# A change to a kernel

A Trainium2 kernel in Tile. Each change is traced through the code before it is run; then its result is given, and at the end why.

## The inputs

From the reference program:

~~~python
D_MODEL = 2048
BATCH = 1
SEQ = 256
DEPTH = 1
ATTN_WIDTH = D_MODEL // 2
CONV_WIDTH = D_MODEL - ATTN_WIDTH
HEAD_DIM = 128
N_HEADS = ATTN_WIDTH // HEAD_DIM
IN_COLS = 3 * ATTN_WIDTH + 2 * CONV_WIDTH
BLOCK = 256
TOP_BLOCKS = 3
Q_CHUNK = 16
CONV_K = 31
N_BUCKETS = 32
MAX_DISTANCE = 128
N_GROUPS = 4
EXPERTS_PER_GROUP = 8
N_EXPERTS = N_GROUPS * EXPERTS_PER_GROUP
EXPERT_TOP_K = 2
D_EXPERT = 256
PLE_DIM = 256
ALPHA = (2 * DEPTH) ** 0.25
BETA = (8 * DEPTH) ** -0.25
LN_EPS = 1e-5
kernel_name = "hymba_moba_conformer_hmoe_deepnorm"
_drawn_inputs = setup_inputs
def setup_inputs(seed: int = 0) -> dict:
    key = jax.random.key(seed)
    ks = jax.random.split(key, 24)
    f32 = jnp.float32
    nrm = lambda k, shape, s: jax.random.normal(k, shape, f32) * s
    return {
        "x": nrm(ks[0], (BATCH, SEQ, D_MODEL), 1.0),
        "p": nrm(ks[1], (DEPTH, BATCH, SEQ, PLE_DIM), 1.0),
        "w_in": nrm(ks[2], (DEPTH, D_MODEL, IN_COLS), D_MODEL ** -0.5),
        "conv_w": nrm(ks[3], (DEPTH, CONV_K, CONV_WIDTH), CONV_K ** -0.5),
        "conv_b": nrm(ks[4], (DEPTH, CONV_WIDTH), 0.02),
        "conv_ln_g": 1.0 + nrm(ks[5], (DEPTH, CONV_WIDTH), 0.02),
        "conv_ln_b": nrm(ks[6], (DEPTH, CONV_WIDTH), 0.02),
        "w_out": nrm(ks[7], (DEPTH, ATTN_WIDTH + CONV_WIDTH, D_MODEL), BETA * D_MODEL ** -0.5),
        "rel_bias": nrm(ks[8], (N_BUCKETS, N_HEADS), 0.5),
        "ln1_g": 1.0 + nrm(ks[9], (DEPTH, D_MODEL), 0.02),
        "ln1_b": nrm(ks[10], (DEPTH, D_MODEL), 0.02),
        "router_g_w": nrm(ks[11], (DEPTH, D_MODEL, N_GROUPS), D_MODEL ** -0.5),
        "router_g_b": nrm(ks[12], (DEPTH, N_GROUPS), 0.01),
        "router_e_w": nrm(ks[13], (DEPTH, D_MODEL, N_EXPERTS), D_MODEL ** -0.5),
        "router_e_b": nrm(ks[14], (DEPTH, N_EXPERTS), 0.01),
        "expert_w_gu": nrm(ks[15], (DEPTH, N_EXPERTS, D_MODEL, 2 * D_EXPERT), D_MODEL ** -0.5),
        "expert_w_down": nrm(ks[16], (DEPTH, N_EXPERTS, D_EXPERT, D_MODEL), BETA * D_EXPERT ** -0.5),
        "ln2_g": 1.0 + nrm(ks[17], (DEPTH, D_MODEL), 0.02),
        "ln2_b": nrm(ks[18], (DEPTH, D_MODEL), 0.02),
        "ple_w": nrm(ks[19], (DEPTH, PLE_DIM, D_MODEL), 0.5 * PLE_DIM ** -0.5),
        "ple_gate_w": nrm(ks[20], (DEPTH, D_MODEL, D_MODEL), D_MODEL ** -0.5),
    }
def setup_inputs(seed=0):
    import zlib
    import numpy as np
    out = dict(_drawn_inputs(seed))
    spreads = {}
    factors = {'conv_b': 3.532,
     'conv_ln_g': 6.003,
     'conv_ln_b': 5.896,
     'router_g_b': 6.491,
     'router_e_b': 5.383,
     'ln2_g': 2.909,
     'ln2_b': 2.928}
    for name, (base, spread) in spreads.items():
        noise = np.random.default_rng([zlib.crc32(name.encode()), seed]).standard_normal(out[name].shape)
        drawn = base * np.exp(spread * noise) if base else spread * noise
        out[name] = __import__('jax').numpy.asarray(drawn.astype(out[name].dtype))
    for name, factor in factors.items():
        out[name] = (out[name] * factor).astype(out[name].dtype)
    return out
~~~

## The kernel

This version passes the check below. Parts that the changes do not touch are left out, as marked.

~~~python
# ... lines 1 to 4 stand in the diff
from concourse import mybir
from concourse._compat import with_exitstack
F32 = mybir.dt.float32
F32R = mybir.dt.float32r
I32 = mybir.dt.int32
AF = mybir.ActivationFunctionType
ALU = mybir.AluOpType
AX = mybir.AxisListType
SP = mybir.EngineType.SP
P = 128
T = 256
NT = 2
D = 2048
KT = D // P
NH = 8
CT = 8
CONV_K = 31
NE = 32
EPG = 8
NG = 4
CH = 512
NCH = D // CH
NB = 32
EPS = 1e-5
# ... lines 29 to 43 stand in the diff
    me = NB // 2
    nf = np.maximum(n, me).astype(np.float32)
    large = me + (np.log(nf / np.float32(me)) / np.log(128 / me) * (NB - me)).astype(np.int32)
    large = np.minimum(large, NB - 1)
    return np.where(n < me, n, large)
def _constants():
    cols, where = [], {}
    def put(name, a):
# ... lines 52 to 56 left out
    put("ident", np.eye(P))
    put("ones", np.ones((P, P)))
    put("tri", (p[:, None] < p[None, :]).astype(np.float32))
    put("st64", (p[:, None] % 64 == np.arange(64)[None]).astype(np.float32))
    put("st32", (p[:, None] % 32 == np.arange(32)[None]).astype(np.float32))
    put("iota", np.tile(np.arange(P), (P, 1)))
    put("descg", np.tile(NG - np.arange(NG), (P, 1)))
    put("desce", np.tile(NE - np.arange(NE), (P, 1)))
    e = np.arange(NE)
    st = np.isin(e, STATIC)
    kmul = np.where(st, 0, NE)
    kadd = np.where(st, -1 - e, NE - 1 - e)
    put("kmul", np.tile(kmul, (P, 1)))
    put("kadd", np.tile(kadd, (P, 1)))
# ... lines 71 to 77 left out
    oh = np.zeros((NB + 1, 384), np.float32)
    oh[_t5_bucket(dist), i] = (dist >= 0)
    oh[NB] = dist < 0
# ... lines 81 to 84 left out
_SMALLS = (("convw", CT * CONV_K), ("convb", CT), ("clng", CT), ("clnb", CT), ("relb", NH),
           ("rw", KT * 36), ("rb", 36), ("g1c", KT), ("b1c", KT), ("pT", 2 * T))
_SW, _o = {}, 0
for _n, _s in _SMALLS:
    _SW[_n] = (_o, _s)
    _o += _s
_SN = _o
_SE = _SW["rw"][0]
_RN = _SW["pT"][0] - _SE
@with_exitstack
def tile_trunk(ctx, tc, xT, x, smalls, consts, win_m, win_v, wout, lnrows,
               gu, dn, plew, wgate, out):
    nc = tc.nc
    PE, ACT, DVE, POOL = nc.tensor, nc.scalar, nc.vector, nc.gpsimd
    @contextmanager
    def later(off):
        p = tc.cur_priority
# ... lines 102 to 107 stand in the diff
    dram = ctx.enter_context(tc.tile_pool(name="dram", bufs=1, space=bass.MemoryType.DRAM))
    wsp = ctx.enter_context(tc.tile_pool(name="ws", bufs=WSB))
    rp = ctx.enter_context(tc.tile_pool(name="rp", bufs=1, side="right"))
    NC1 = _CE
    cst = base.tile([P, NC1], F32, name="cst")
    z = [base.tile([P, D], F32, name=f"z{t}") for t in range(NT)]
    epsc = base.tile([P, 1], F32, name="epsc")
    DVE.memset(epsc, EPS)
    stM, stA, stB = ExitStack(), ExitStack(), ExitStack()
    mp = stM.enter_context(tc.tile_pool(name="mp", bufs=1, side="right"))
    ap = stA.enter_context(tc.tile_pool(name="ap", bufs=1))
    cst2 = ap.tile([P, _CONST.shape[1] - NC1], F32, name="cst2")
    sml = ap.tile([P, _SE], F32, name="sml")
    def C(name):
        o, n = _CW[name]
        return cst[:, o:o + n] if o < NC1 else cst2[:, o - NC1:o - NC1 + n]
# ... lines 124 to 126 left out
    def pst(shape, name, tag):
        return ps.tile(shape, F32, tag=tag, bufs={"g": 4, "d": 2, "x": 2}[tag], name=name)
    def load(src, name):
        t = ringp.tile([P, D], F32, tag="ring", name=name)
        nc.sync.dma_start(t, src)
        return t
    def split(src, h, l):
        ACT.copy(h, src)
        DVE.tensor_tensor(l, src, h.bitcast(F32), op=ALU.subtract)
    def wsplit(src, name):
        h = wsp.tile([P, CH], F32R, tag="wh", name=f"{name}h")
        l = wsp.tile([P, CH], F32R, tag="wl", name=f"{name}l")
        split(src, h, l)
        return h, l
    def mm3(o, lh, ll, rh, rl, start, stop):
        PE.matmul(o, lh, rh, start=start, stop=False)
        PE.matmul(o, lh, rl, start=False, stop=False)
        PE.matmul(o, ll, rh, start=False, stop=stop)
    def rstd_of(var, r, tmp):
        ACT.activation(r, var, AF.Sqrt, bias=epsc, scale=1.0)
        DVE.reciprocal(r, r)
        DVE.tensor_scalar(tmp, var, EPS, None, op0=ALU.add)
        DVE.tensor_tensor(tmp, tmp, r, op=ALU.mult)
        DVE.tensor_tensor(tmp, tmp, r, op=ALU.mult)
        DVE.tensor_scalar(tmp, tmp, -0.5, 1.5, op0=ALU.mult, op1=ALU.add)
        DVE.tensor_tensor(r, r, tmp, op=ALU.mult)
    wa0 = load(win_m[24], "wa0")
    xstage = [ringp.tile([P, D], F32, tag="ring", name=f"xT{i}") for i in range(2)]
# ... lines 155 to 230 left out
    def conv_norm():
# ... lines 232 to 244 left out
        for c in range(CT):
            DVE.tensor_tensor(yall[:, c], yall[:, c], crs, op=ALU.mult)
            cs = ap.tile([P, T], F32, tag="sg", bufs=2, name=f"cs{c}")
# ... lines 248 to 250 left out
    for h in range(NH):
# ... lines 252 to 259 left out
        qT = ap.tile([P, T], F32, tag="qT", bufs=2, name=f"qT{h}")
        kT = ap.tile([P, T], F32, tag="kT", bufs=2, name=f"kT{h}")
        ACT.copy(qT, pq)
        ACT.copy(kT, pk)
        s = pst([P, CH], f"s{h}", "x")
        PE.matmul(s[:, 0:P], qT[:, 0:P], kT[:, 0:P], start=True, stop=True)
        PE.matmul(s[:, P:P + T], qT[:, P:T], kT, start=True, stop=True)
        pr = ap.tile([P, 3 * P], F32, tag="pr", bufs=2, name=f"pr{h}")
        DVE.scalar_tensor_tensor(pr[:, 0:P], s[:, 0:P], SCALE, biasn[:, h, P:T], op0=ALU.mult, op1=ALU.add)
        DVE.scalar_tensor_tensor(pr[:, P:], s[:, P:P + T], SCALE, biasn[:, h], op0=ALU.mult, op1=ALU.add)
        nm = ap.tile([P, 2], F32, tag="nm", bufs=2, name=f"nm{h}")
        DVE.tensor_reduce(nm[:, 0:1], pr[:, 0:P], axis=AX.X, op=ALU.max, negate=True)
        DVE.tensor_reduce(nm[:, 1:2], pr[:, P:], axis=AX.X, op=ALU.max, negate=True)
# ... lines 273 to 279 stand in the diff
        tp = pst([P, CH], f"tp{h}", "x")
        for i in range(3):
            PE.transpose(tp[:, i * P:(i + 1) * P], pr[:, i * P:(i + 1) * P], C("ident"))
        pt = ap.tile([P, 3 * P], F32, tag="pt", bufs=2, name=f"pt{h}")
        ACT.copy(pt, tp[:, :3 * P])
        av = pst([P, CH], f"av{h}", "d")[:, :T]
        hs = slice(h * P, (h + 1) * P)
        PE.matmul(av, v[0][:, hs], pt[:, 0:T], start=True, stop=False)
# ... lines 288 to 293 stand in the diff
        o, n = _SW[name]
        return rw[:, o - _SE:o - _SE + n]
    lng = bp.tile([P, D], F32, name="lng")
    lnb = bp.tile([P, D], F32, name="lnb")
    st1 = [bp.tile([P, NCH, 6], F32, name=f"st1{t}") for t in range(NT)]
    def stats(zt, st, c):
        DVE.bn_stats(st[:, c], zt[:, c * CH:(c + 1) * CH])
    def router_setup():
# ... lines 302 to 312 stand in the diff
        gbp = pst([P, 2, 36], "gbp", "x")
        PE.matmul(gbp[:, 0], C("ones"), gbs[:, 0], start=True, stop=True)
        PE.matmul(gbp[:, 1], C("ones"), gbs[:, 1], start=True, stop=False)
        PE.matmul(gbp[:, 1], C("ones")[0:1], R_("rb")[0:1], start=False, stop=True)
        gb = bp.tile([P, 2, 36], F32, name="gb")
        ACT.copy(gb, gbp)
        return gW, gb
    lgp = pst([P, CH], "lgp", "g")[:, :T]
    for c in range(NCH):
        o = [pst([P, CH], f"po{c}{t}", "g") for t in range(NT)]
        for gi, g in enumerate((2, 3, 0, 1)):
            w = load(wout[c, g], f"wo{c}{g}")
            for k in range(4):
                kt = g * 4 + k
                wh, wl = wsplit(w[:, k * CH:(k + 1) * CH], f"wso{c}{kt}")
                for t in range(NT):
                    ts_ = slice(t * P, (t + 1) * P)
                    mm3(o[t], mixh[kt][:, ts_], mixl[kt][:, ts_], wh, wl,
                        gi == 0 and k == 0, gi == 3 and k == 3)
        if c == 0:
            gW, gb = router_setup()
        zT = bp.tile([P, 4, T], F32, tag="zT", bufs=2, name=f"zT{c}")
        for t in range(NT):
            cs = slice(c * CH, (c + 1) * CH)
            DVE.scalar_tensor_tensor(z[t][:, cs], z[t][:, cs], ALPHA, o[t], op0=ALU.mult, op1=ALU.add)
            stats(z[t], st1[t], c)
            tp = pst([P, 4, P], f"zp{t}{c}", "x")
            for k in range(4):
                kt = c * 4 + k
                PE.transpose(tp[:, k], z[t][:, kt * P:(kt + 1) * P], C("ident"))
            ACT.copy(zT[:, :, t * P:(t + 1) * P], tp)
        for k in range(4):
            kt = c * 4 + k
# ... lines 346 to 515 stand in the diff
            gs = [gu[i, g] for g in range(4)]
            ds_ = [dn[i, k] for k in range(2)]
        else:
            e = nc.values_load(order[0:1, i:i + 1], engines=[SP], min_val=0, max_val=NE - 1,
                               skip_runtime_bounds_check_because="an expert's index from a permutation")
            gs = [gu[bass.ds(e, 1), g].rearrange("o p f -> (o p) f") for g in range(4)]
            ds_ = [dn[bass.ds(e, 1), k].rearrange("o p f -> (o p) f") for k in range(2)]
        return f"{kind[0]}{i}", gs, ds_
    def activate(nat, w, name):
        at = rp.tile([P, T], F32, tag="at", bufs=2, name=f"at{name}")
# ... lines 526 to 578 stand in the diff
                    poss[:, t, r0:r0 + G].unsqueeze(2).to_broadcast([P, G, M]), op=ALU.is_equal)
                if G > 1:
                    DVE.tensor_copy(S[:, t, b, P:W], S[:, t, b, :W - P].bitcast(F32))
                DVE.tensor_tensor(
                    Sw[:, t].rearrange("p (g m) -> p g m", g=G),
                    S[:, t, b, :P].bitcast(F32).rearrange("p (g m) -> p g m", g=G),
                    combs[:, t, r0:r0 + G].unsqueeze(2).to_broadcast([P, G, M]), op=ALU.mult)
# ... lines 586 to 595 stand in the diff
                kt = q * 2 + k
                i = 0
                for t in range(NT):
                    for hx in (hh, hl):
                        PE.matmul(xp[:, k].rearrange("p (b s) -> p b s", b=2),
# ... lines 601 to 614 stand in the diff
        st = {128: None, 64: "st64", 32: "st32"}[M]
        srcs = [sources(("rank", r0 + e)) for e in range(G)]
        folds = []
        for e in range(G):
            _, gs, _ = srcs[e]
            s0 = b * P + e * M
            pg = pst([P, CH], f"pg{name}{e}", "g")
            for g in range(4):
                gp = load(gs[g], f"gu{name}{e}{g}")
                for k in range(4):
                    kt = g * 4 + k
                    j = kt % G
                    PE.matmul(pg[j * M:(j + 1) * M], XT[kt // 2][:, kt % 2, s0:s0 + M],
                              gp[:, k * CH:(k + 1) * CH],
                              start=kt < G, stop=kt >= KT - G, tile_position=(0, j * M) if G > 1 else None)
                yield
# ... lines 631 to 641 left out
        at = activate(nat, w, name)
        tp = pst([P, 2, P], f"atp{name}", "x")
# ... lines 644 to 660 left out
        for e in range(G):
            _, _, ds_ = srcs[e]
            dp = [load(ds_[k], f"dn{name}{e}{k}") for k in range(2)]
            for q in range(4 // G):
# ... lines 665 to 671 left out
                for n in range(q * G, (q + 1) * G):
                    j = (n + e) % G
                    js = slice(j * M, (j + 1) * M)
                    split(dps[js], Yh[n][js], Yl[n][js])
            yield
            yield
        for n in range(NCH):
            for t in range(NT):
                o = pst([P, CH], f"so{name}{n}{t}", "x")
                ts_ = slice(t * P, (t + 1) * P)
                sct = tabs[n % G]
                PE.matmul(o, sct[:, ts_], Yh[n], start=True, stop=False)
                PE.matmul(o, sct[:, ts_], Yl[n], start=False, stop=True)
                zs = z[t][:, n * CH:(n + 1) * CH]
                DVE.tensor_tensor(zs, zs, o, op=ALU.add)
                if done:
                    done(t, n)
    st2 = [rp.tile([P, NCH, 6], F32, name=f"st2{t}") for t in range(NT)]
# ... lines 690 to 697 stand in the diff
            if i + 1 < len(PAIRS):
# ... lines 699 to 707 stand in the diff
                next(s0)
                m += 1
                for _ in range((n + 1) * 6 // 16 - n * 6 // 16):
                    next(s1)
                    m += 1
                if m >= DENSE_EVERY:
                    m -= DENSE_EVERY
                    next(sd, None)
            for _ in s1:
                pass
            for _ in s0:
                m += 1
                if m >= DENSE_EVERY:
                    m -= DENSE_EVERY
                    next(sd, None)
        else:
            n = 0
            for st_ in (s0, s1):
                for _ in st_:
                    n += 1
                    if n % 4 == 2:
                        next(sd, None)
        for _ in sd:
# ... lines 731 to 758 stand in the diff
                for t in range(NT):
                    ts_ = slice(t * P, (t + 1) * P)
                    mm3(o[t], h2h[:, kt, ts_], h2l[:, kt, ts_], wh, wl, kt == 0, kt == KT - 1)
        for t in range(NT):
            sg = dp_.tile([P, CH], F32, tag="osg", bufs=4, name=f"osg{c}{t}")
            ACT.activation(sg, o[t], AF.Sigmoid)
            DVE.tensor_tensor(sg, sg, ple[t][:, cs], op=ALU.mult)
            DVE.tensor_tensor(sg, sg, z[t][:, cs], op=ALU.add)
            nc.sync.dma_start(out[t * P:(t + 1) * P, cs], sg)
def _layout(i):
# ... lines 769 to 773 left out
    d["xT"] = f(xx.T.reshape(2, 8, P, T).transpose(0, 2, 1, 3).reshape(2, P, D))
    d["x"] = f(xx)
    sm = np.zeros((P, _SN), np.float32)
# ... lines 777 to 817 left out
~~~

## The check

Each version is built for the chip and then run in the instruction-level simulator with its race detector on. The run must end, and the outputs must be finite and agree with the reference within bounds. A version can fail by a data race, a semaphore race, a deadlock, NaN or inf, wrong values, a read of memory that it has not written, or a refusal by the build. The simulator fills memory that was never written with NaN and refuses most reads of bytes that still belong to an earlier tile. Tile gives a tile its slot at its first write; tiles of one tag take their slots in the order in which the code first writes them, while other ready work may be reordered; a deadlock over slots is found when the kernel is built.

## Change 1, to the kernel above

~~~diff
--- before.py
+++ after.py
@@ -1,4 +1,5 @@
 from contextlib import ExitStack, contextmanager, nullcontext
+from itertools import chain
 import numpy as np
 import concourse.bass as bass
 import concourse.tile as tile
@@ -29,15 +30,15 @@
 ALPHA = 2.0 ** 0.25
 SCALE = P ** -0.5
 RING = 6
-STATIC = ()
-PAIRS = (((16, 32), (4, 128), 0), ((8, 64), (10, 64), 1), ((20, 32), (5, 128), 2),
-         ((12, 64), (14, 64), None), ((24, 32), (6, 128), 3), ((28, 32), (7, 128), None))
+STATIC = (0,)
+PAIRS = (((15, 32), (3, 128), 0), ((7, 64), (9, 64), 1), ((19, 32), (4, 128), 2),
+         ((11, 64), (13, 64), None), ((23, 32), (5, 128), None), ((27, 32), (6, 128), None))
+AFF_LATE = 0
 CONV_LATE = 600
 CNORM_AT, CNORM_LATE = 2, 300
 DENSE_EVERY = 4
 GATHER_LATE = 0
 EXP_AT = 4
-PLE_LATE = 0
 WSB = 3
 def _t5_bucket(n):
     n = np.maximum(n, 0)
@@ -102,6 +103,21 @@
         tc.cur_priority = p + off
         yield
         tc.cur_priority = p
+    @contextmanager
+    def in_order():
+        traced = nc.cur_bb.bb.instructions
+        mark = traced[-1]
+        yield
+        start = next(k for k in reversed(range(len(traced))) if traced[k] is mark) + 1
+        prev = {}
+        for i in traced[start:]:
+            if i.engine in (PE.engine, ACT.engine, DVE.engine):
+                if i.engine in prev:
+                    tc.add_manual_dep(
+                        i, prev[i.engine].name,
+                        mybir.DependencyInfo(mybir.DependencyClass.NoSync, mybir.DependencyReason.DATA),
+                        reason="in_order")
+                prev[i.engine] = i
     base = ctx.enter_context(tc.tile_pool(name="base", bufs=1))
     ringp = ctx.enter_context(tc.tile_pool(name="ring", bufs=RING))
     ps = ctx.enter_context(tc.tile_pool(name="ps", bufs=1, space=bass.MemoryType.PSUM))
@@ -273,7 +289,7 @@
         sm = ap.tile([P, 2], F32, tag="sm", bufs=2, name=f"sm{h}")
         with tc.issue_after(last_silu.ins) if h >= EXP_AT else nullcontext():
             ACT.activation(pr[:, 0:P], pr[:, 0:P], AF.Exp, bias=nm[:, 0:1], accum_out=sm[:, 0:1])
-            ACT.activation(pr[:, P:], pr[:, P:], AF.Exp, bias=nm[:, 1:2], accum_out=sm[:, 1:2])
+            last_exp = ACT.activation(pr[:, P:], pr[:, P:], AF.Exp, bias=nm[:, 1:2], accum_out=sm[:, 1:2])
         DVE.reciprocal(sm, sm)
         DVE.tensor_scalar(pr[:, 0:P], pr[:, 0:P], sm[:, 0:1], None, op0=ALU.mult)
         DVE.tensor_scalar(pr[:, P:], pr[:, P:], sm[:, 1:2], None, op0=ALU.mult)
@@ -288,6 +304,10 @@
         PE.matmul(av[:, P:], v[1][:, hs], pt[:, T:], start=False, stop=True)
         split(av, mixh[h], mixl[h])
     stA.close()
+    dum = rp.tile([P, 1], F32, name="dum")
+    with tc.issue_after(last_exp.ins):
+        ACT.activation(dum, epsc, AF.Sqrt)
+    sp = ctx.enter_context(tc.tile_pool(name="sp", bufs=1))
     bp = stB.enter_context(tc.tile_pool(name="bp", bufs=1))
     rw = bp.tile([P, _RN], F32, name="rw")
     def R_(name):
@@ -302,11 +322,14 @@
         nc.sync.dma_start(rw, smalls[:, _SE:_SE + _RN])
         nc.sync.dma_start(lng, lnrows[0:1].to_broadcast([P, D]))
         nc.sync.dma_start(lnb, lnrows[1:2].to_broadcast([P, D]))
+        ACT.mul(lng, lng, ALPHA)
+        ACT.mul(lnb, lnb, ALPHA)
         rw3 = R_("rw").rearrange("p (k n) -> p k n", k=KT)
-        gW = bp.tile([P, KT, 36], F32, name="gW")
-        bW = bp.tile([P, KT, 36], F32, name="bW")
+        gW = rw3
+        bW = bp.tile([P, 4, T], F32, tag="zT", bufs=2, name="bW")
+        bW = bW.rearrange("p k t -> p (k t)")[:, :KT * 36].rearrange("p (k n) -> p k n", k=KT)
+        DVE.tensor_tensor(bW, rw3, R_("b1c").unsqueeze(2).to_broadcast([P, KT, 36]), op=ALU.mult)
         DVE.tensor_tensor(gW, rw3, R_("g1c").unsqueeze(2).to_broadcast([P, KT, 36]), op=ALU.mult)
-        DVE.tensor_tensor(bW, rw3, R_("b1c").unsqueeze(2).to_broadcast([P, KT, 36]), op=ALU.mult)
         gbs = bp.tile([P, 2, 36], F32, name="gbs")
         DVE.tensor_reduce(gbs[:, 0], gW.rearrange("p k n -> p n k"), axis=AX.X, op=ALU.add)
         DVE.tensor_reduce(gbs[:, 1], bW.rearrange("p k n -> p n k"), axis=AX.X, op=ALU.add)
@@ -346,170 +369,63 @@
             PE.matmul(lgp[:36], gW[:, kt], zT[:, k], start=kt == 0, stop=kt == KT - 1)
     stM.close()
     hp = ctx.enter_context(tc.tile_pool(name="hp", bufs=1, side="right"))
-    def norm_stats(st, pool, name):
-        mv = pool.tile([P, 2], F32, name=f"mv{name}")
-        DVE.bn_aggr(mv, st)
-        r = pool.tile([P, 1], F32, name=f"r{name}")
-        tmp = pool.tile([P, 1], F32, name=f"rt{name}")
-        rstd_of(mv[:, 1:2], r, tmp)
-        return mv, r
+    def norm_stats(sts, pool, name):
+        mv = pool.tile([P, NT, 2], F32, name=f"mv{name}")
+        for t in range(NT):
+            DVE.bn_aggr(mv[:, t], sts[t])
+        r = pool.tile([P, NT], F32, name=f"r{name}")
+        tmp = pool.tile([P, NT], F32, name=f"rt{name}")
+        rstd_of(mv[:, :, 1], r, tmp)
+        nmr = pool.tile([P, NT], F32, name=f"nmr{name}")
+        DVE.scalar_tensor_tensor(nmr, mv[:, :, 0], -1.0, r, op0=ALU.mult, op1=ALU.mult)
+        return [(mv[:, t, 0:1], r[:, t:t + 1], nmr[:, t:t + 1]) for t in range(NT)]
     def transposed(zt, t, c, Th, Tl, name):
         tp = pst([P, 4, P], f"tr{name}{t}{c}", "x")
         for k in range(4):
             kt = c * 4 + k
             PE.transpose(tp[:, k], zt[:, kt * P:(kt + 1) * P], C("ident"))
         split(tp, Th[:, c * 4:c * 4 + 4, t * P:(t + 1) * P], Tl[:, c * 4:c * 4 + 4, t * P:(t + 1) * P])
-    mvr = [norm_stats(st1[t], bp, f"n1{t}") for t in range(NT)]
     hTh = hp.tile([P, KT, T], F32R, name="hTh")
     hTl = hp.tile([P, KT, T], F32R, name="hTl")
-    hh = [hp.tile([P, D], F32R, name=f"hh{t}") for t in range(NT)]
-    hl = [hp.tile([P, D], F32R, name=f"hl{t}") for t in range(NT)]
+    stH = ExitStack()
+    hhp = stH.enter_context(tc.tile_pool(name="hhp", bufs=1, side="right"))
+    hh = [hhp.tile([P, D], F32R, name=f"hh{t}") for t in range(NT)]
+    hl = [hhp.tile([P, D], F32R, name=f"hl{t}") for t in range(NT)]
     gbc = rp.tile([P, 2, KT], F32, name="gbc")
     DVE.tensor_copy(gbc[:, 0], R_("g1c"))
     DVE.tensor_copy(gbc[:, 1], R_("b1c"))
     def first_norm(c):
         cs = slice(c * CH, (c + 1) * CH)
         for t in range(NT):
-            mv, r = mvr[t]
-            DVE.tensor_scalar(z[t][:, cs], z[t][:, cs], mv[:, 0:1], r, op0=ALU.subtract, op1=ALU.mult)
-            split(z[t][:, cs], hh[t][:, cs], hl[t][:, cs])
+            ACT.activation(z[t][:, cs], z[t][:, cs], AF.Identity, bias=mvr[t][2], scale=mvr[t][1])
+    def turn(c):
+        return [pst([P, 2, T], f"trh{c}{j}", "x") for j in range(2)]
+    def turn_one(tp, c, j):
+        for k in range(2):
+            kt = c * 4 + j * 2 + k
+            for t in range(NT):
+                PE.transpose(tp[j][:, k, t * P:(t + 1) * P], z[t][:, kt * P:(kt + 1) * P], C("ident"))
+    def affine_one(tp, tmp, c, j, k, eng):
+        kt = c * 4 + j * 2 + k
+        g_, b_ = gbc[:, 0, kt:kt + 1], gbc[:, 1, kt:kt + 1]
+        if eng is DVE:
+            DVE.tensor_scalar(tmp[:, j * 2 + k], tp[j][:, k], g_, b_, op0=ALU.mult, op1=ALU.add)
+        else:
+            ACT.activation(tmp[:, j * 2 + k], tp[j][:, k], AF.Identity, bias=b_, scale=g_)
+    def first_split(c, t, eng=None):
+        cs = slice(c * CH, (c + 1) * CH)
+        if eng is DVE:
+            DVE.tensor_copy(hh[t][:, cs], z[t][:, cs])
+        else:
+            ACT.copy(hh[t][:, cs], z[t][:, cs])
+        DVE.tensor_tensor(hl[t][:, cs], z[t][:, cs], hh[t][:, cs].bitcast(F32), op=ALU.subtract)
     def first_affine(c):
         cs = slice(c * CH, (c + 1) * CH)
         for t in range(NT):
             DVE.tensor_tensor(z[t][:, cs], z[t][:, cs], lng[:, cs], op=ALU.mult)
             DVE.tensor_tensor(z[t][:, cs], z[t][:, cs], lnb[:, cs], op=ALU.add)
-            transposed(z[t], t, c, hTh, hTl, "h")
-            ACT.mul(z[t][:, cs], z[t][:, cs], ALPHA)
-    def behind(ins):
-        return tc.issue_after(ins.ins)
-    lgT = bp.tile([36, T], F32, name="lgT")
-    ACT.copy(lgT, lgp[:36])
-    lps = pst([P, NT, 36], "lps", "d")
-    for t in range(NT):
-        PE.transpose(lps[:, t], lgT[:, t * P:(t + 1) * P], C("ident")[:36, :36])
-    lg = bp.tile([P, NT, 36], F32, name="lg")
-    nmu = bp.tile([P, NT], F32, name="nmu")
-    for t in range(NT):
-        mv, r = mvr[t]
-        DVE.tensor_scalar(nmu[:, t:t + 1], mv[:, 0:1], -1.0, None, op0=ALU.mult)
-        DVE.scalar_tensor_tensor(lg[:, t], gb[:, 0], nmu[:, t:t + 1], lps[:, t], op0=ALU.mult, op1=ALU.add)
-        DVE.scalar_tensor_tensor(lg[:, t], lg[:, t], r, gb[:, 1], op0=ALU.mult, op1=ALU.add)
-    G_ = lg[:, :, 0:NG]
-    E_ = lg[:, :, NG:]
-    def rt(name, n, pool=None):
-        return (pool or bp).tile([P, NT, n], F32, name=name)
-    def bc(a, n):
-        return a.to_broadcast([P, NT, n])
-    def cb(name, n):
-        return C(name).unsqueeze(1).to_broadcast([P, NT, n])
-    def first_max(src, desc, n, name):
-        m = rt(f"{name}m", 1)
-        DVE.tensor_reduce(m, src, axis=AX.X, op=ALU.max)
-        q = rt(f"{name}q", n)
-        DVE.tensor_tensor(q, src, bc(m, n), op=ALU.is_equal)
-        DVE.tensor_tensor(q, q, cb(desc, n), op=ALU.mult)
-        mq = rt(f"{name}mq", 1)
-        DVE.tensor_reduce(mq, q, axis=AX.X, op=ALU.max)
-        oh = rt(f"{name}oh", n)
-        DVE.tensor_tensor(oh, q, bc(mq, n), op=ALU.is_equal)
-        return m, oh
-    gm, goh = first_max(G_, "descg", NG, "g")
-    gd = rt("gd", NG)
-    DVE.tensor_tensor(gd, G_, bc(gm, NG), op=ALU.subtract)
-    ACT.activation(gd, gd, AF.Exp)
-    pg_ = rt("pg_", 1)
-    DVE.tensor_reduce(pg_, gd, axis=AX.X, op=ALU.add)
-    gmask = rt("gmask", NG)
-    DVE.tensor_scalar(gmask, goh, -1.0, 1e30, op0=ALU.add, op1=ALU.mult)
-    el = rt("el", NE)
-    for t in range(NT):
-        DVE.tensor_tensor(el[:, t].rearrange("p (g e) -> p g e", g=NG),
-                          E_[:, t].rearrange("p (g e) -> p g e", g=NG),
-                          gmask[:, t].unsqueeze(2).to_broadcast([P, NG, EPG]), op=ALU.add)
-    m1, oh1 = first_max(el, "desce", NE, "e")
-    el2 = rt("el2", NE)
-    DVE.tensor_scalar(el2, oh1, -2e30, None, op0=ALU.mult)
-    DVE.tensor_tensor(el2, el2, el, op=ALU.add)
-    m2, oh2 = first_max(el2, "desce", NE, "f")
-    rr = rt("rr", 1)
-    DVE.tensor_tensor(rr, m2, m1, op=ALU.subtract)
-    ACT.activation(rr, rr, AF.Exp)
-    den = rt("den", 1)
-    DVE.tensor_scalar(den, rr, 1.0, None, op0=ALU.add)
-    DVE.tensor_tensor(den, den, pg_, op=ALU.mult)
-    c1 = rt("c1", 1)
-    DVE.reciprocal(c1, den)
-    c2 = rt("c2", 1)
-    DVE.tensor_tensor(c2, c1, rr, op=ALU.mult)
-    Aas = rt("Aas", NE)
-    aas = DVE.tensor_tensor(Aas, oh1, oh2, op=ALU.add)
-    comb = rt("comb", NE, rp)
-    cmb2 = rt("cmb2", NE)
-    DVE.tensor_tensor(comb, oh1, bc(c1, NE), op=ALU.mult)
-    DVE.tensor_tensor(cmb2, oh2, bc(c2, NE), op=ALU.mult)
-    DVE.tensor_tensor(comb, comb, cmb2, op=ALU.add)
-    cnt = pst([P, CH], "cnt", "d")
-    PE.matmul(cnt[:, 0:NE], C("ones"), Aas[:, 0], start=True, stop=False)
-    PE.matmul(cnt[:, 0:NE], C("ones"), Aas[:, 1], start=False, stop=True)
-    PE.matmul(cnt[:NE, 64:65], Aas[:, 0], C("ones")[:, 0:1], start=True, stop=False)
-    PE.matmul(cnt[:NE, 64:65], Aas[:, 1], C("ones")[:, 0:1], start=False, stop=True)
-    pos = pst([P, NT, NE], "pos", "d")
-    PE.matmul(pos[:, 0], C("tri"), Aas[:, 0], start=True, stop=True)
-    PE.matmul(pos[:, 1], C("ones"), Aas[:, 0], start=True, stop=False)
-    PE.matmul(pos[:, 1], C("tri"), Aas[:, 1], start=False, stop=True)
-    krow = bp.tile([NE, NE], F32, name="krow")
-    DVE.tensor_tensor(krow, cnt[:NE, 0:NE], C("kmul")[:NE], op=ALU.mult)
-    DVE.tensor_tensor(krow, krow, C("kadd")[:NE], op=ALU.add)
-    kcol = bp.tile([NE, 1], F32, name="kcol")
-    DVE.tensor_scalar(kcol, cnt[:NE, 64:65], C("kmulc")[:NE], C("kaddc")[:NE], op0=ALU.mult, op1=ALU.add)
-    kgt = bp.tile([NE, NE], F32, name="kgt")
-    DVE.tensor_scalar(kgt, krow, kcol, None, op0=ALU.is_gt)
-    rank = bp.tile([NE, 1], F32, name="rank")
-    DVE.tensor_reduce(rank, kgt, axis=AX.X, op=ALU.add)
-    perm = bp.tile([NE, NE], F32, name="perm")
-    DVE.tensor_scalar(perm, C("iota")[:NE, :NE], rank, None, op0=ALU.is_equal)
-    ordp = pst([P, CH], "ordp", "d")
-    PE.matmul(ordp[0:1, 0:NE], C("ecol")[:NE], perm, start=True, stop=True)
     order = rp.tile([1, NE], I32, name="order")
-    odi = DVE.tensor_copy(order, ordp[0:1, 0:NE])
-    pm = rt("pm", NE)
-    DVE.tensor_scalar(pm, pos, 1.0, None, op0=ALU.add)
-    DVE.tensor_tensor(pm, pm, Aas, op=ALU.mult)
-    DVE.tensor_scalar(pm, pm, -1.0, None, op0=ALU.add)
-    tps = pst([P, CH], "tps", "d")
-    for t in range(NT):
-        PE.transpose(tps[:NE, t * P:(t + 1) * P], pm[:, t], C("ident"))
-        PE.transpose(tps[:NE, T + t * P:T + (t + 1) * P], comb[:, t], C("ident"))
-    tsb = bp.tile([NE, 2 * T], F32, name="tsb")
-    ACT.copy(tsb, tps[:NE])
-    srt = pst([P, 2, NT, NE], "srt", "d")
-    for i in range(2):
-        for t in range(NT):
-            PE.matmul(srt[:, i, t], tsb[:, i * T + t * P:i * T + (t + 1) * P], perm, start=True, stop=True)
-    sc = rp.tile([P, 2, NT, NE], F32, name="sc")
-    DVE.tensor_copy(sc, srt)
-    poss = sc[:, 0]
-    combs = sc[:, 1]
-    with behind(aas):
-        first_norm(0)
-    with behind(odi):
-        for c in range(1, NCH):
-            first_norm(c)
-    pT = bp.tile([P, 2, T], F32, name="pT")
-    o_ = _SW["pT"][0]
-    pdr = dram.tile([NT, P, D], F32, name="pdr")
-    with later(PLE_LATE):
-        pw = [load(plew[k], f"pw{k}") for k in range(2)]
-        nc.sync.dma_start(pT, smalls[:, o_:o_ + 2 * T].rearrange("p (k t) -> p k t", k=2))
-        for t in range(NT):
-            for c in range(NCH):
-                cs = slice(c * CH, (c + 1) * CH)
-                pl = pst([P, CH], f"pl{c}{t}", "g")
-                for k in range(2):
-                    PE.matmul(pl, pT[:, k, t * P:(t + 1) * P], pw[k][:, cs], start=k == 0, stop=k == 1)
-                ple = bp.tile([P, CH], F32, tag="ple", bufs=3, name=f"ple{t}{c}")
-                ACT.copy(ple, pl)
-                nc.gpsimd.dma_start(pdr[t, :, cs], ple)
+    comb = rp.tile([P, NT, NE], F32, name="comb")
     def sources(src):
         kind, i = src
         if kind == "static":
@@ -526,53 +442,200 @@
         ACT.activation(at, nat[:, :T], AF.Silu)
         DVE.scalar_tensor_tensor(at, at, w, nat[:, T:], op0=ALU.mult, op1=ALU.mult)
         return at
-    def dense(src, cw_):
-        name, gs, ds_ = sources(src)
-        F = [pst([P, CH], f"F{name}_{t}", "g") for t in range(NT)]
-        for g in range(4):
-            gp = load(gs[g], f"gu{name}{g}")
-            for k in range(4):
-                kt = g * 4 + k
-                wh, wl = wsplit(gp[:, k * CH:(k + 1) * CH], f"wsg{name}{kt}")
+    class Dense:
+        def __init__(self, src, cw_):
+            self.cw_ = cw_
+            self.name, self.gs, self.ds_ = sources(src)
+            self.gp, self.ws = {}, {}
+            self.at = 0
+        def fetch(self, g):
+            self.gp[g] = load(self.gs[g], f"gu{self.name}{g}")
+        def fetch_down(self):
+            self.dp = [load(self.ds_[k], f"dn{self.name}{k}") for k in range(2)]
+        def prep(self, kt):
+            if kt // 4 not in self.gp:
+                self.fetch(kt // 4)
+            k = kt % 4
+            self.ws[kt] = wsplit(self.gp[kt // 4][:, k * CH:(k + 1) * CH], f"wsg{self.name}{kt}")
+        def mm(self, kt):
+            if kt == 0:
+                self.F = [pst([P, CH], f"F{self.name}_{t}", "g") for t in range(NT)]
+            wh, wl = self.ws.pop(kt)
+            for t in range(NT):
+                ts_ = slice(t * P, (t + 1) * P)
+                mm3(self.F[t], hTh[:, kt, ts_], hTl[:, kt, ts_], wh, wl, kt == 0, kt == KT - 1)
+            self.at = kt + 1
+        def steps(self):
+            while self.at < KT:
+                kt = self.at
+                if kt not in self.ws:
+                    self.prep(kt)
+                self.mm(kt)
+                if self.at % 4 == 0:
+                    yield
+            yield from self.down()
+        def down(self):
+            name = self.name
+            ah = rp.tile([P, 2, T], F32R, tag="dah", name=f"dah{name}")
+            al = rp.tile([P, 2, T], F32R, tag="dal", name=f"dal{name}")
+            for t in range(NT):
+                at = activate(self.F[t], self.cw_(t), f"{name}{t}")
+                tp = pst([P, 2, P], f"dtp{name}{t}", "x")
+                for k in range(2):
+                    PE.transpose(tp[:, k], at[:, k * P:(k + 1) * P], C("ident"))
+                split(tp, ah[:, :, t * P:(t + 1) * P], al[:, :, t * P:(t + 1) * P])
+            if not hasattr(self, "dp"):
+                self.fetch_down()
+            dp = self.dp
+            for n in range(NCH):
+                cs = slice(n * CH, (n + 1) * CH)
+                o = [pst([P, CH], f"do{name}{n}{t}", "g") for t in range(NT)]
+                for k in range(2):
+                    wh, wl = wsplit(dp[k][:, cs], f"wsd{name}{n}{k}")
+                    for t in range(NT):
+                        ts_ = slice(t * P, (t + 1) * P)
+                        mm3(o[t], ah[:, k, ts_], al[:, k, ts_], wh, wl, k == 0, k == 1)
                 for t in range(NT):
-                    ts_ = slice(t * P, (t + 1) * P)
-                    mm3(F[t], hTh[:, kt, ts_], hTl[:, kt, ts_], wh, wl, kt == 0, kt == KT - 1)
+                    DVE.tensor_tensor(z[t][:, cs], z[t][:, cs], o[t], op=ALU.add)
+                if n == 1:
+                    yield
             yield
-        ah = rp.tile([P, 2, T], F32R, tag="dah", name=f"dah{name}")
-        al = rp.tile([P, 2, T], F32R, tag="dal", name=f"dal{name}")
-        for t in range(NT):
-            at = activate(F[t], cw_(t), f"{name}{t}")
-            tp = pst([P, 2, P], f"dtp{name}{t}", "x")
-            for k in range(2):
-                PE.transpose(tp[:, k], at[:, k * P:(k + 1) * P], C("ident"))
-            split(tp, ah[:, :, t * P:(t + 1) * P], al[:, :, t * P:(t + 1) * P])
-        dp = [load(ds_[k], f"dn{name}{k}") for k in range(2)]
-        for n in range(NCH):
-            cs = slice(n * CH, (n + 1) * CH)
-            o = [pst([P, CH], f"do{name}{n}{t}", "g") for t in range(NT)]
-            for k in range(2):
-                wh, wl = wsplit(dp[k][:, cs], f"wsd{name}{n}{k}")
-                for t in range(NT):
-                    ts_ = slice(t * P, (t + 1) * P)
-                    mm3(o[t], ah[:, k, ts_], al[:, k, ts_], wh, wl, k == 0, k == 1)
-            for t in range(NT):
-                DVE.tensor_tensor(z[t][:, cs], z[t][:, cs], o[t], op=ALU.add)
-            if n == 1:
-                yield
-        yield
-    for c in range(NCH):
-        first_affine(c)
-    stB.close()
-    stC = ExitStack()
-    cp = stC.enter_context(tc.tile_pool(name="cp", bufs=1))
-    def gather(blocks, name):
-        S = cp.tile([P, NT, 2, 224], F32R, tag="S", bufs=1, name=f"S{name}")
-        info = []
+    def rt(name, n):
+        return bp.tile([P, NT, n], F32, name=name)
+    def bc(a, n):
+        return a.to_broadcast([P, NT, n])
+    def cb(name, n):
+        return C(name).unsqueeze(1).to_broadcast([P, NT, n])
+    def first_max(src, desc, n, name):
+        m = rt(f"{name}m", 1)
+        DVE.tensor_reduce(m, src, axis=AX.X, op=ALU.max)
+        q = rt(f"{name}q", n)
+        DVE.tensor_tensor(q, src, bc(m, n), op=ALU.is_equal)
+        DVE.tensor_tensor(q, q, cb(desc, n), op=ALU.mult)
+        mq = rt(f"{name}mq", 1)
+        DVE.tensor_reduce(mq, q, axis=AX.X, op=ALU.max)
+        oh = rt(f"{name}oh", n)
+        DVE.tensor_tensor(oh, q, bc(mq, n), op=ALU.is_equal)
+        return m, oh
+    lg = rt("lg", 36)
+    G_ = lg[:, :, 0:NG]
+    E_ = lg[:, :, NG:]
+    gd, pg_, gmask, el, el2 = rt("gd", NG), rt("pg_", 1), rt("gmask", NG), rt("el", NE), rt("el2", NE)
+    rr, den, c1, c2, Aas, cmb2, pm = (rt(n, w) for n, w in (
+        ("rr", 1), ("den", 1), ("c1", 1), ("c2", 1), ("Aas", NE), ("cmb2", NE), ("pm", NE)))
+    perm = bp.tile([NE, NE], F32, name="perm")
+    sc = rp.tile([P, 2, NT, NE], F32, name="sc")
+    poss = sc[:, 0]
+    combs = sc[:, 1]
+    def routing():
+        lps = pst([P, NT, 36], "lps", "d")
+        for t in range(NT):
+            PE.transpose(lps[:, t], lgT[:, t * P:(t + 1) * P], C("ident")[:36, :36])
+        yield
+        for t in range(NT):
+            mu, r, _ = mvr[t]
+            nmu = bp.tile([P, 1], F32, name=f"nmu{t}")
+            DVE.tensor_scalar(nmu, mu, -1.0, None, op0=ALU.mult)
+            DVE.scalar_tensor_tensor(lg[:, t], gb[:, 0], nmu, lps[:, t], op0=ALU.mult, op1=ALU.add)
+            DVE.scalar_tensor_tensor(lg[:, t], lg[:, t], r, gb[:, 1], op0=ALU.mult, op1=ALU.add)
+        gm, goh = first_max(G_, "descg", NG, "g")
+        DVE.tensor_scalar(gmask, goh, -1.0, 1e30, op0=ALU.add, op1=ALU.mult)
+        for t in range(NT):
+            DVE.tensor_tensor(el[:, t].rearrange("p (g e) -> p g e", g=NG),
+                              E_[:, t].rearrange("p (g e) -> p g e", g=NG),
+                              gmask[:, t].unsqueeze(2).to_broadcast([P, NG, EPG]), op=ALU.add)
+        DVE.tensor_tensor(gd, G_, bc(gm, NG), op=ALU.subtract)
+        yield
+        m1, oh1 = first_max(el, "desce", NE, "e")
+        yield
+        DVE.tensor_scalar(el2, oh1, -2e30, None, op0=ALU.mult)
+        DVE.tensor_tensor(el2, el2, el, op=ALU.add)
+        m2, oh2 = first_max(el2, "desce", NE, "f")
+        DVE.tensor_tensor(Aas, oh1, oh2, op=ALU.add)
+        DVE.tensor_tensor(rr, m2, m1, op=ALU.subtract)
+        cnt = pst([P, CH], "cnt", "d")
+        PE.matmul(cnt[:, 0:NE], C("ones"), Aas[:, 0], start=True, stop=False)
+        PE.matmul(cnt[:, 0:NE], C("ones"), Aas[:, 1], start=False, stop=True)
+        PE.matmul(cnt[:NE, 64:65], Aas[:, 0], C("ones")[:, 0:1], start=True, stop=False)
+        PE.matmul(cnt[:NE, 64:65], Aas[:, 1], C("ones")[:, 0:1], start=False, stop=True)
+        pos = pst([P, NT, NE], "pos", "d")
+        PE.matmul(pos[:, 0], C("tri"), Aas[:, 0], start=True, stop=True)
+        PE.matmul(pos[:, 1], C("ones"), Aas[:, 0], start=True, stop=False)
+        PE.matmul(pos[:, 1], C("tri"), Aas[:, 1], start=False, stop=True)
+        yield
+        ACT.activation(gd, gd, AF.Exp)
+        ACT.activation(rr, rr, AF.Exp)
+        yield
+        krow = bp.tile([NE, NE], F32, name="krow")
+        DVE.tensor_tensor(krow, cnt[:NE, 0:NE], C("kmul")[:NE], op=ALU.mult)
+        kcol = bp.tile([NE, 1], F32, name="kcol")
+        DVE.tensor_scalar(kcol, cnt[:NE, 64:65], C("kmulc")[:NE], C("kaddc")[:NE], op0=ALU.mult, op1=ALU.add)
+        DVE.tensor_tensor(krow, krow, C("kadd")[:NE], op=ALU.add)
+        kgt = bp.tile([NE, NE], F32, name="kgt")
+        DVE.tensor_scalar(kgt, krow, kcol, None, op0=ALU.is_gt)
+        rank = bp.tile([NE, 1], F32, name="rank")
+        DVE.tensor_reduce(rank, kgt, axis=AX.X, op=ALU.add)
+        DVE.tensor_scalar(perm, C("iota")[:NE, :NE], rank, None, op0=ALU.is_equal)
+        ordp = pst([P, CH], "ordp", "d")
+        PE.matmul(ordp[0:1, 0:NE], C("ecol")[:NE], perm, start=True, stop=True)
+        DVE.tensor_scalar(pm, pos, 1.0, None, op0=ALU.add)
+        DVE.tensor_tensor(pm, pm, Aas, op=ALU.mult)
+        DVE.tensor_scalar(pm, pm, -1.0, None, op0=ALU.add)
+        DVE.tensor_copy(order, ordp[0:1, 0:NE])
+        yield
+        DVE.tensor_reduce(pg_, gd, axis=AX.X, op=ALU.add)
+        DVE.tensor_scalar(den, rr, 1.0, None, op0=ALU.add)
+        DVE.tensor_tensor(den, den, pg_, op=ALU.mult)
+        DVE.reciprocal(c1, den)
+        DVE.tensor_tensor(c2, c1, rr, op=ALU.mult)
+        DVE.tensor_tensor(comb, oh1, bc(c1, NE), op=ALU.mult)
+        DVE.tensor_tensor(cmb2, oh2, bc(c2, NE), op=ALU.mult)
+        DVE.tensor_tensor(comb, comb, cmb2, op=ALU.add)
+        tps = pst([P, CH], "tps", "d")
+        for t in range(NT):
+            PE.transpose(tps[:NE, t * P:(t + 1) * P], pm[:, t], C("ident"))
+            PE.transpose(tps[:NE, T + t * P:T + (t + 1) * P], comb[:, t], C("ident"))
+        yield
+        tsb = bp.tile([36, 2 * T], F32, tag="lgT", name="tsb")[:NE]
+        ACT.copy(tsb, tps[:NE])
+        srt = pst([P, 2, NT, NE], "srt", "d")
+        for i in range(2):
+            for t in range(NT):
+                PE.matmul(srt[:, i, t], tsb[:, i * T + t * P:i * T + (t + 1) * P], perm, start=True, stop=True)
+        yield
+        DVE.tensor_copy(sc, srt)
+        yield
+    class Hidden:
+        def __init__(self, c):
+            self.c = c
+        def norm(self):
+            first_norm(self.c)
+        def turn(self):
+            self.tp = turn(self.c)
+            for j in range(2):
+                turn_one(self.tp, self.c, j)
+        def affine(self, *on):
+            self.tmp = bp.tile([P, 4, T], F32, tag="zT", bufs=2, name=f"tmh{self.c}")
+            for i in range(4):
+                affine_one(self.tp, self.tmp, self.c, i // 2, i % 2, on[i])
+        def split(self):
+            for j in range(2):
+                kt = self.c * 4 + j * 2
+                split(self.tmp[:, 2 * j:2 * j + 2], hTh[:, kt:kt + 2], hTl[:, kt:kt + 2])
+    hid = [Hidden(c) for c in range(NCH)]
+    static = Dense(("static", STATIC[0]), lambda t: comb[:, t, STATIC[0]:STATIC[0] + 1])
+    for g in range(4):
+        static.fetch(g)
+    static.fetch_down()
+    for kt in range(WSB):
+        static.prep(kt)
+    def gather_steps(blocks, name, info, XT):
+        S = sp.tile([P, NT, 2, 224], F32R, tag="S", bufs=1, name=f"S{name}")
         for b, (r0, M) in enumerate(blocks):
             G = P // M
             W = (2 * G - 1) * M
             io = C("iota")[:, :M].unsqueeze(1).to_broadcast([P, G, M])
-            Sw = cp.tile([P, NT, P], F32, tag="Sw", name=f"Sw{name}{b}")
+            Sw = sp.tile([P, NT, P], F32, tag="Sw", name=f"Sw{name}{b}")
             for t in range(NT):
                 DVE.tensor_tensor(
                     S[:, t, b, :P].rearrange("p (g m) -> p g m", g=G), io,
@@ -586,10 +649,10 @@
             wp = pst([P, 2], f"wp{name}{b}", "x")
             for t in range(NT):
                 PE.matmul(wp[:, 0:1], Sw[:, t], C("ones")[:, 0:1], start=t == 0, stop=t == 1)
-            w = cp.tile([P, 1], F32, tag="w", bufs=4, name=f"w{name}{b}")
+            w = sp.tile([P, 1], F32, tag="w", bufs=4, name=f"w{name}{b}")
             ACT.copy(w, wp[:, 0:1])
             info.append((r0, M, w, S, f"{name}{b}"))
-        XT = []
+        yield
         for q in range(8):
             xp = pst([P, 2, T], f"xp{name}{q}", "x")
             for k in range(2):
@@ -601,14 +664,76 @@
                                   hx[t][:, kt * P:(kt + 1) * P], S[:, t, :, :P],
                                   start=i == 0, stop=i == 3)
                         i += 1
-            xs = cp.tile([P, 2, T], F32, tag="XT", bufs=10, name=f"XT{name}{q}")
+            xs = sp.tile([P, 2, T], F32, tag="XT", bufs=10, name=f"XT{name}{q}")
             kt = 2 * q
             ACT.activation(xs[:, 0], xp[:, 0], AF.Identity, bias=gbc[:, 1, kt:kt + 1], scale=gbc[:, 0, kt:kt + 1])
             kt += 1
             DVE.tensor_scalar(xs[:, 1], xp[:, 1], gbc[:, 0, kt:kt + 1], gbc[:, 1, kt:kt + 1],
                               op0=ALU.mult, op1=ALU.add)
             XT.append(xs)
+            yield
+    def gather(blocks, name):
+        info, XT = [], []
+        for _ in gather_steps(blocks, name, info, XT):
+            pass
         return info, XT
+    first = ([], [])
+    G0 = gather_steps(PAIRS[0][:2], "p0", *first)
+    R = routing()
+    with in_order():
+        lgT = bp.tile([36, 2 * T], F32, tag="lgT", name="lgT")[:, :T]
+        ACT.copy(lgT, lgp[:36])
+        mvr = norm_stats(st1, bp, "n1")
+        next(R)
+        hid[0].norm()
+        hid[0].turn()
+        next(R)
+        hid[0].affine(ACT, ACT, ACT, DVE)
+        next(R)
+        hid[0].split()
+        hid[1].norm()
+        static.mm(0)
+        static.mm(1)
+        next(R)
+        hid[1].turn()
+        next(R)
+        static.prep(3)
+        static.mm(2)
+        hid[1].affine(ACT, DVE, ACT, DVE)
+        next(R)
+        static.mm(3)
+        hid[1].split()
+        static.prep(4)
+        next(R)
+        static.prep(5)
+        static.mm(4)
+        next(R)
+        static.mm(5)
+        static.prep(6)
+        next(R)
+        hid[2].norm()
+        static.prep(7)
+        hid[3].norm()
+        static.mm(6)
+        static.mm(7)
+        for c in range(NCH):
+            for t in range(NT):
+                first_split(c, t)
+        next(G0)
+        for q in range(8):
+            next(G0)
+        hid[2].turn()
+        hid[2].affine(ACT, DVE, ACT, DVE)
+        hid[2].split()
+        hid[3].turn()
+        hid[3].affine(ACT, DVE, ACT, DVE)
+        hid[3].split()
+    with later(AFF_LATE):
+        for c in range(NCH):
+            first_affine(c)
+    stB.close()
+    stC = ExitStack()
+    cp = stC.enter_context(tc.tile_pool(name="cp", bufs=1))
     def block(info, XT, b, before_down=None, done=None):
         r0, M, w, S, name = info
         G = P // M
@@ -690,8 +815,24 @@
     def done(t, c):
         stats(z[t], st2[t], c)
     def dense_rank(r):
-        return dense(("rank", r), lambda t: combs[:, t, r:r + 1])
-    nxt = [gather(PAIRS[0][:2], "p0")]
+        return Dense(("rank", r), lambda t: combs[:, t, r:r + 1]).steps()
+    ple = []
+    def embedding(pool):
+        pT = pool.tile([P, 2, T], F32, name="pT")
+        o_ = _SW["pT"][0]
+        nc.sync.dma_start(pT, smalls[:, o_:o_ + 2 * T].rearrange("p (k t) -> p k t", k=2))
+        pw = [load(plew[k], f"pw{k}") for k in range(2)]
+        ple.extend(pool.tile([P, D], F32, name=f"ple{t}") for t in range(NT))
+        yield
+        for c in range(NCH):
+            cs = slice(c * CH, (c + 1) * CH)
+            for t in range(NT):
+                pl = pst([P, CH], f"pl{c}{t}", "g")
+                for k in range(2):
+                    PE.matmul(pl, pT[:, k, t * P:(t + 1) * P], pw[k][:, cs], start=k == 0, stop=k == 1)
+                ACT.copy(ple[t][:, cs], pl)
+            yield
+    nxt = [first]
     for i, (b0, b1, side) in enumerate(PAIRS):
         info, XT = nxt[0]
         def ahead():
@@ -699,9 +840,16 @@
                 with later(GATHER_LATE):
                     nxt[0] = gather(PAIRS[i + 1][:2], f"p{i + 1}")
         last = done if i == len(PAIRS) - 1 else None
+        if last:
+            stH.close()
+            gp_ = ctx.enter_context(tc.tile_pool(name="gp", bufs=1, side="right"))
+            sd = embedding(gp_)
         s0 = block(info[0], XT, 0, ahead if b0[1] == 32 else None, last if b0[1] == 32 else None)
         s1 = block(info[1], XT, 1, None if b0[1] == 32 else ahead, None if b0[1] == 32 else last)
-        sd = dense_rank(side) if side is not None else iter(())
+        if not last:
+            sd = dense_rank(side) if side is not None else iter(())
+            if i == 0:
+                sd = chain(static.steps(), sd)
         if b0[1] == 32:
             m = 0
             for n in range(16):
@@ -731,28 +879,24 @@
             pass
     stC.close()
     dp_ = ctx.enter_context(tc.tile_pool(name="dp", bufs=1))
-    g2 = dp_.tile([P, D], F32, name="g2")
+    g2 = gp_.tile([P, D], F32, name="g2")
     b2 = dp_.tile([P, D], F32, name="b2")
     nc.sync.dma_start(g2, lnrows[2:3].to_broadcast([P, D]))
     nc.sync.dma_start(b2, lnrows[3:4].to_broadcast([P, D]))
     h2h, h2l = hTh, hTl
-    mvr = [norm_stats(st2[t], dp_, f"n2{t}") for t in range(NT)]
+    mvr = norm_stats(st2, dp_, "n2")
     for c in range(NCH):
         for t in range(NT):
-            mv, r = mvr[t]
+            mu, r, _ = mvr[t]
             cs = slice(c * CH, (c + 1) * CH)
-            DVE.scalar_tensor_tensor(z[t][:, cs], z[t][:, cs], mv[:, 0:1], g2[:, cs], op0=ALU.subtract, op1=ALU.mult)
+            DVE.scalar_tensor_tensor(z[t][:, cs], z[t][:, cs], mu, g2[:, cs], op0=ALU.subtract, op1=ALU.mult)
             DVE.scalar_tensor_tensor(z[t][:, cs], z[t][:, cs], r, b2[:, cs], op0=ALU.mult, op1=ALU.add)
             transposed(z[t], t, c, h2h, h2l, "H")
-    ple = [dp_.tile([P, D], F32, name=f"plr{t}") for t in range(NT)]
     for c in range(NCH):
         cs = slice(c * CH, (c + 1) * CH)
         o = [pst([P, CH], f"pe{c}{t}", "g") for t in range(NT)]
         for g in range(4):
             w = load(wgate[c, g], f"wg{c}{g}")
-            if c == 0 and g == 3:
-                for t in range(NT):
-                    nc.sync.dma_start(ple[t], pdr[t])
             for k in range(4):
                 kt = g * 4 + k
                 wh, wl = wsplit(w[:, k * CH:(k + 1) * CH], f"wse{c}{kt}")
~~~

### Trace

1. The hunks in order.
   - Imports gain `chain`. `STATIC = (0,)`, new `PAIRS`, `AFF_LATE` added, `PLE_LATE` gone.
   - `in_order` adds NoSync edges per engine.
   - `last_exp`, tile `dum`, and left-side pool `sp` are new.
   - `router_setup` scales `lng`/`lnb`, puts `gW` over `rw` and `bW` in a `zT` slot.
   - `norm_stats` handles both row tiles. `hh`/`hl` move to `hhp`.
   - First norm, routing and the first gather become hand-ordered pieces; `dense` becomes class `Dense`.
   - S, Sw, w and XT move to `sp`.
   - The embedding stays in SBUF, in `gp`, after `stH.close()`. `g2` goes to `gp_`.

2. Does every expert get served? For e=0, `kmul` is 0 and `kadd` is -1, so its key is -1, while every other key is at least 0. It ranks 31. The pairs cover 15-18, 3, 7-8, 9-10, 19-22, 4, 11-12, 13-14, 23-26, 5, 27-30 and 6; dense covers 0, 1, 2. That makes 0..30 once each, plus the static expert. Capacity: 512 assignments give rank 3 at most 512/4=128, rank 7 at most 64, rank 15 at most 32. Each equals its M, so no token is dropped. `kmulc`/`kaddc` are defined in left-out lines.

3. `gW = rw3` in place: `bW` is computed first from intact `rw3`, then `gW` overwrites the same elements. `rb`, `g1c` and `b1c` are other columns. `bW` needs 16·36=576 of 1024 floats; its last reader is the second reduce, traced before `zT0`. With two slots, bW, zT0, then zT1 after bW's release.

4. ALPHA: the old code formed (n·g+b)·ALPHA. Now `lng` and `lnb` carry ALPHA, so `first_affine` gives the same value. `hTh` uses `gbc`, copied from unscaled `g1c`/`b1c`, so the hidden state is not scaled. `nmr` = -mu·r and Identity computes r·z - mu·r, which is the norm. [P,1] slices are legal scale and bias operands on ScalarE.

5. Routing yields: lps, gd, m1, pos, Exp, order, tps, srt, sc: nine. `next(R)` calls inside `in_order`: after mvr, hid0.turn, hid0.affine, mm(1), hid1.turn, hid1.affine, prep(4), mm(4), prep(6): nine. So `sc` is written before `next(G0)` reads `poss`, and `comb` at the seventh call, before static's down. `lgT` and `mvr` are bound before the first call.

6. PSUM tag "d", two slots: lps is read before cnt; cnt and pos live; `krow` and `kcol` read cnt before ordp; pos and ordp are read before tps; srt takes the other slot. Tag "x", two: each `turn` takes both, `affine` releases both, and R uses no x in between. wp and xp come after hid[1] is done, hid[2].turn after the last xp. Tag "g": lgp is read by `ACT.copy(lgT, ...)`; F then holds two, leaving two for the blocks' pg. `tsb` reuses lgT's single slot after the lps transposes, the last readers of lgT.

7. Could ACT and DVE collide on tp[j] in `affine(ACT, DVE, ACT, DVE)`? They share a bank, and ScalarE beside VectorE reads there collide, as the Trainium skill's PSUM page states. Both go through one tile, and Tile serialises same-bank accesses of two engines within a tensor.

8. Weight-split slots, WSB=3: prep 0,1,2 fill three; mm(0), mm(1) free two; prep 3; mm 2; mm 3; prep 4; prep 5; mm 4; mm 5; prep 6, 7; mm 6, 7. Never over three. mm(0..3) read hTh after hid[0].split, mm(4..7) after hid[1].split, and mm(8) comes later in `steps`, after hid[3].split.

9. Ring, six slots: four fetches plus two down tiles fill it. gp[0] ends at prep(3), gp[1] at prep(7), both before the blocks' first load. Then gp2, gp3, dp0, dp1 are held, and a block needs one for gate/up or two for down: six at most. Each block load is consumed before its yield. `embedding` holds two pw tiles and blocks need two. No cycle found.

10. `in_order` edges: `add_manual_dep(i, prev.name)` has the later instruction first, the same sense as `issue_after`'s edge to the named instruction. All edges follow trace order, which steps 6, 8 and 9 found feasible. Data waits are left to Tile.

11. Space while bp lives, in bytes. base: z 16384 plus printed constants about 2850; ring 49152; ws 12288; sp 3584+1024+20480+128=25216; bp: rw 2592, lng/lnb 16384, zT 8192, lgT 2048, st1 192, gbs/gb 576, the rest about 3700, so about 33700; hp+hhp 65536; rp printed about 7400. The sum is near 212.6 thousand, against about 208 KiB. The margin is a few hundred bytes and left-out lines may add tiles, so the total cannot be closed. The reuses in step 3 and of lgT go toward it. This stays the main doubt.

12. Later phases: cp loses what sp gained. `stH.close()` at i=5 follows the p5 gather, traced in iteration 4, the last reader of hh/hl. gp needs 2048+16384+8192=26624, below hhp's 32768. The last pair takes the M=32 branch and drains `sd`, so all `ple` columns are written before the gate reads them.

13. z order: hh/hl split and the turns read normalised z before `first_affine` rewrites it; static's down adds to z afterwards, through traced dependencies. In the last pair only the blocks add to z, with `done` on s0, drained last, so `st2` sees final values. `dum` is written and never read, which is harmless.

14. Weighing: no race, stale read or slot cycle follows from the printed lines. The only open risk is a build refusal for space. The riskiest new access is `combs`/`poss` in the early gather, closed by the ninth `next(R)` ahead of `next(G0)`. A pass is expected.

Verdict before the run: it passes the check (chance of passing: 80 in 100).

### Result

The version passed the check.

## Why change 1 passed

A near version deadlocked:

~~~text
DeadlockException: Deadlock detected!
Tile gup0002_4599 (needed by I-4600, InstDMACopy from kernel.py::147) is waiting for a slot of tag 'ring' of pool 'ring' (bufs=6); all of that tag's slots are held by dns00_4134, dns01_4136, gup0000_4587, gup0001_4593, gus02_4130, gus03_4132.
Tile wsgs011h_4645 (needed by I-4647, InstTensorCopy from kernel.py::150) is waiting for a slot of tag 'wh' of pool 'ws' (bufs=3); all of that tag's slots are held by wsgs010h_4635, wsgs08h_4615, wsgs09h_4625.
Tile xpp00_4425 (needed by I-4426, InstMatmult from kernel.py::663) is waiting for a slot of tag 'x' of pool 'ps' (bufs=2); all of that tag's slots are held by trh20_4415, trh21_4416.
[cut]
~~~

From that version to this one:

~~~diff
--- before.py
+++ after.py
@@ -721,7 +721,7 @@
                 first_split(c, t)
         next(G0)
-        hid[2].turn()
         for q in range(8):
             next(G0)
+        hid[2].turn()
         hid[2].affine(ACT, DVE, ACT, DVE)
         hid[2].split()
~~~

The fragile place is PSUM tag `x`, which has two slots. `hid[2].turn()` takes both, as `trh20` and `trh21`, and only `hid[2].affine(...)` reads them out.

In the near version the eight `next(G0)` calls stood between the two. Each one needs an `x` slot for its `xp` tile. `in_order` chains PE, ACT and DVE in traced order, so `affine`'s reads are queued behind the `ACT.activation` and `DVE.tensor_scalar` that read the `xp` tiles. `xpp00` waited for a slot that only `affine` could free, while `affine` stood behind the readers of `xpp00`. The message prints this: `xpp00` waits, held by `trh20` and `trh21`.

The other two waits likely follow. `wsgs08h` to `wsgs010h` stay held because `mm(8)` needs `hTh` from `hid[2].split()`. `gup0000` and `gup0001` stay in the ring because the blocks need XT from the gather.

Here `hid[2].turn()` stands after the loop, directly before `hid[2].affine(ACT, DVE, ACT, DVE)`, so every `xp` tile is read before both slots are taken. The slot count and `in_order` come from the code, the holders from the message.

On a chip. No chip run of this version is shown, and a pass in the simulator leaves that open.

The trace in hindsight. The forecast was right. Step 6 decided it: `turn` takes both `x` slots, `affine` releases both, and "hid[2].turn after the last xp". Step 10 leaned on that for the in-order edges, without spelling out that those edges would turn a misplaced `turn` into a cycle. The recounts hold: nine yields against nine `next(R)` calls, at most three weight-split slots, and step 11's terms add to 212526 bytes. Step 11's total rested partly on left-out lines, and the pass settles that the build found space. It also settles step 10's guess about the sense of `add_manual_dep` as far as building goes. Step 2 touched left-out lines, for `kmulc`/`kaddc`, and step 6 did not count the PSUM tiles of the blocks' down matmuls, whose lines are left out.

To carry over. When traced order is pinned on PE, ACT and DVE, check for each tag that no step which takes all its slots is followed by another user of the same tag before the reads that free a slot for it.
